# A change to a kernel

A Trainium2 kernel in Tile. Each change is traced through the code before it is run; then its result is given, and at the end why.

## The inputs

From the reference program:

~~~python
D_MODEL = 1024
BATCH = 1
SEQ = 512
DEPTH = 1
CHUNK = 64
N_PREV_CHUNKS = 8
BAND_CHUNKS = N_PREV_CHUNKS + 1
N_HEADS = 16
HEAD_DIM = 64
D_ATTN = N_HEADS * HEAD_DIM
D_CONV = D_MODEL
CONV_WIDTH = 3
MAX_REL = 256
D_FF = 4 * D_MODEL
N_BRANCHES = 2
EPS = 1e-6
NEG_INF = -1e30
DEPTH_2 = 2
F32 = jnp.float32
N_MIXERS = 4
GRID_W = 64
MEM_LEN = 256
NORM_EPS = 1e-6
ATT_HEADS = 16
ATT_KV_HEADS = 4
ATT_HEAD_DIM = D_MODEL // ATT_HEADS
ATT_Q_W = ATT_HEADS * ATT_HEAD_DIM
ATT_KV_W = ATT_KV_HEADS * ATT_HEAD_DIM
ROPE_THETA = 10000.0
WINDOW = 128
ATT_BLOCK = 128
NA_ROWS_MAX = 8
NA_COLS = 16
NA_QCOLS = 16
NA_KCOLS = NA_QCOLS + NA_COLS
X_HEADS = 4
X_HEAD_DIM = 128
X_W = X_HEADS * X_HEAD_DIM
HG_KEY_DIM = 128
HG_HEADS = D_MODEL // HG_KEY_DIM
HG_VAL_DIM = D_MODEL // HG_HEADS
HG_W = HG_HEADS * HG_KEY_DIM
HG_CHUNK = 16
SSM_INNER = 2 * D_MODEL
SSM_HEAD_DIM = 64
SSM_HEADS = SSM_INNER // SSM_HEAD_DIM
SSM_GROUPS = 8
SSM_HEADS_PER_GROUP = SSM_HEADS // SSM_GROUPS
def setup_inputs(seed=0):
    out = dict(first_inputs(seed))
    for name, value in second_inputs(seed + 1).items():
        if name != "x":
            out[name + "_2"] = value
    return out
def setup_inputs(seed=0):
    import zlib
    import numpy as np
    out = dict(_drawn_inputs(seed))
    spreads = {}
    factors = {'q_norm_g': 8.0,
     'k_norm_g': 8.0,
     'conv_b': 4.901,
     'b_gate': 8.0,
     'mem_norm_g_2': 4.602,
     'a_sink_2': 8.0,
     'b_lb_logits_2': 60.632,
     'ffn_conv_b_2': 4.283,
     'b_norm_g_2': 8.0}
    for name, (base, spread) in spreads.items():
        noise = np.random.default_rng([zlib.crc32(name.encode()), seed]).standard_normal(out[name].shape)
        drawn = base * np.exp(spread * noise) if base else spread * noise
        out[name] = jnp.asarray(drawn.astype(out[name].dtype))
    for name, factor in factors.items():
        out[name] = (out[name] * factor).astype(out[name].dtype)
    return out
~~~

## The kernel

This version passes the check below. Parts that the changes do not touch are left out, as marked.

~~~python
import math
from contextlib import ExitStack
import numpy as np
import concourse.bacc as bacc
import concourse.bass as bass
import concourse.tile as tile
from concourse import mybir
F32 = mybir.dt.float32
F32R = mybir.dt.float32r
I32 = mybir.dt.int32
U32 = mybir.dt.uint32
AF = mybir.ActivationFunctionType
ALU = mybir.AluOpType
PSUM = bass.MemoryType.PSUM
# ... lines 15 to 23 stand in the diff
RSQRT_MAGIC = 1597463007.0
DFF1 = 4096
DFF2 = 2816
NF2 = DFF2 // P
_COLS = {}
def _col(name, n):
    first = max((b for _, b in _COLS.values()), default=0)
# ... lines 31 to 44 left out
class Kernel:
    def __init__(self, ctx, tc, dram, dbg=None, stages=3):
        self.tc = tc
        self.nc = tc.nc
        self.dram = dram
# ... lines 50 to 58 left out
        self.sp = pool("small", 6)
        self.pa = pool("acc", 4, space=PSUM)
        self.pq = pool("part", 4, space=PSUM)
    def nm(self, s):
        self.n += 1
        return f"{s}_{self.n}"
    def c(self, name, shape=(P, T), dt=F32):
# ... lines 66 to 82 stand in the diff
    def col(self, name, i=0, n=1):
        a, _ = _COLS[name]
        return self.cols[:, a + i : a + i + n]
    def dbg(self, name, tiles):
        if self.dbg_to is None or name not in self.dbg_to:
            return
        for i, t in enumerate(tiles):
# ... lines 90 to 102 stand in the diff
        lo = make(name + "l", (P, T), F32R)
        self.split_into(hi, lo, src, scale)
        return hi, lo
    def split_into(self, hi, lo, src, scale=None):
        nc = self.nc
        if scale is None:
# ... lines 109 to 113 left out
    def weights(self, src, n):
        nc = self.nc
        raw = self.wp.tile([P, 1024], F32, name=self.nm("wr"), tag="wr", bufs=3)
        hi = self.wp.tile([P, 1024], F32R, name=self.nm("wh"), tag="wh", bufs=2)
        lo = self.wp.tile([P, 1024], F32R, name=self.nm("wl"), tag="wl", bufs=2)
        nc.sync.dma_start(raw[:, :n], src)
        nc.scalar.copy(hi[:, :n], raw[:, :n])
        nc.vector.tensor_tensor(lo[:, :n], raw[:, :n], hi[:, :n].bitcast(F32), op=ALU.subtract)
        return hi, lo
    def mm3(self, out, wh, wl, xh, xl, first, last):
        nc = self.nc
        nc.tensor.matmul(out, wh, xh, start=first, stop=False)
        nc.tensor.matmul(out, wh, xl, start=False, stop=False)
        nc.tensor.matmul(out, wl, xh, start=False, stop=last)
    def proj_fm(self, w, oc, xs, evac, width=T):
        out = self.acc()[:, :width]
        nk = len(xs)
        groups = [8] * (nk // 8) + ([nk % 8] if nk % 8 else [])
        if nk == 12:
            groups = [6, 6]
        k = 0
        for g in groups:
            wh, wl = self.weights(w[oc, :, k : k + g, :].rearrange("p k c -> p (k c)"), g * P)
            for i in range(g):
                s = slice(i * P, i * P + P)
                self.mm3(out, wh[:, s], wl[:, s], xs[k][0], xs[k][1], k == 0, k == nk - 1)
                k += 1
        return evac(out)
    def proj_tm(self, w, g, xs, evac, ntok=4):
        outs = [self.acc() for _ in range(ntok)]
        for kk in range(4):
            wh, wl = self.weights(w[g, kk], 1024)
            for i in range(2):
                k = 2 * kk + i
                ws = slice(i * 512, i * 512 + 512)
                for t in range(ntok):
                    s = slice(t * P, t * P + P)
                    xh, xl = xs[k]
                    nc = self.nc
                    nc.tensor.matmul(outs[t], xh[:, s], wh[:, ws], start=k == 0, stop=False)
                    nc.tensor.matmul(outs[t], xl[:, s], wh[:, ws], start=False, stop=False)
                    nc.tensor.matmul(outs[t], xh[:, s], wl[:, ws], start=False, stop=k == KC - 1)
        for t in range(ntok):
            evac(t, outs[t])
# ... lines 158 to 161 left out
        for _ in range(3):
# ... lines 163 to 166 left out
    def sq_add(self, acc, src, width=T):
        nc = self.nc
        if acc is None:
            acc = self.c("sqs", (P, width))
            nc.scalar.activation(acc, src, AF.Square)
            return acc
        sq = self.e("sq", width)
        nc.scalar.activation(sq, src, AF.Square)
        nc.gpsimd.tensor_tensor(acc, acc, sq, op=ALU.add)
        return acc
# ... lines 177 to 183 stand in the diff
        nc.vector.tensor_scalar(v, cps[:, :nt], 1.0 / dim, EPS, op0=ALU.mult, op1=ALU.add)
        r = self.sp.tile([P, nt], F32, name=self.nm("rstd"), tag=f"rstd{nt}", bufs=4)
        self.rsqrt(r, v)
        if not row:
            return r, None
# ... lines 189 to 195 stand in the diff
        return r, rb
    def run(self):
# ... lines 198 to 202 left out
        self.gq = self.kp.tile([P, 1], F32, name="gq")
        nc.vector.tensor_scalar_mul(self.gq, self.col("q_g"), 0.125)
        h = self.block1()
        if self.stages >= 2:
            h = self.layer(h, 0)
        if self.stages >= 3:
# ... lines 209 to 214 stand in the diff
        hs = []
        acc = None
        for i in range(KC):
            t = self.e("x")
            nc.sync.dma_start(t, dram["x"][i])
# ... lines 220 to 228 stand in the diff
            tg = self.gate1(8 + i, hs, rowb)
            def evac(ps, tg=tg):
                o = self.c("mp")
# ... lines 232 to 239 stand in the diff
                o = self.e("mg")
                nc.vector.scalar_tensor_tensor(o, ga[i], 1.0, ps, op0=ALU.add, op1=ALU.mult)
                nc.gpsimd.tensor_tensor(o, o, part[i], op=ALU.add)
                return self.split(o, 0.5, "m")
            merged.append(self.proj_fm(dram["w_attn_proj"], i, yattn, evac))
        acc = None
        res, h2 = [], []
        for i in range(KC):
            t = self.c("xr")
            nc.sync.dma_start(t, dram["x"][i])
            def evac(ps, t=t, i=i):
                nc.vector.tensor_tensor(t, ps, t, op=ALU.add)
                return self.split(t, self.col("norm2_g", i), "g")
# ... lines 253 to 260 stand in the diff
            for j in range(8):
                def evac(ps):
                    t = self.e("u")
# ... lines 264 to 270 stand in the diff
                    nc.vector.tensor_tensor(res[i], ps, res[i], op=ALU.add)
# ... lines 272 to 281 stand in the diff
            return t
        return self.proj_fm(self.dram["w_gate"], j, hs, evac)
    def conv1(self, i, hs, rowb):
# ... lines 285 to 294 left out
        wc = lambda j: self.col("conv_w", 8 * j + i)
        nc.vector.tensor_scalar(y, cg, wc(2), self.col("conv_b", i), op0=ALU.mult, op1=ALU.add)
        nc.vector.scalar_tensor_tensor(y[:, 1:], cg[:, : T - 1], wc(1), y[:, 1:], op0=ALU.mult, op1=ALU.add)
        nc.vector.scalar_tensor_tensor(y[:, 2:], cg[:, : T - 2], wc(0), y[:, 2:], op0=ALU.mult, op1=ALU.add)
# ... lines 299 to 400 stand in the diff
        for i in range(KC):
            t = self.e("mem", 256)
            nc.sync.dma_start(t, dram["mem"][i])
            hl = self.c("mm", (P, 2, 256), F32R)
            self.split_into(hl[:, 0, :], hl[:, 1, :], t, self.col("mem_g", i))
            mem.append((hl[:, 0, :], hl[:, 1, :]))
            acc = self.sq_add(acc, t, 256)
        return mem, self.stats(acc, D, 256)
    def memory_kv(self, layer):
        nc, dram = self.nc, self.dram
        mem, (rcol, rowb) = self.memory()
        ks, vs = [], []
        for j in range(4):
            if j % 2 == 0:
                t2 = self.c("mk", (P, 2, 256))
            k = t2[:, j % 2, :]
            self.proj_fm(dram["w_mem_k"][layer], j, mem, lambda ps: nc.vector.tensor_tensor(k, ps, rowb, op=ALU.mult), 256)
# ... lines 418 to 459 stand in the diff
        nc, dram = self.nc, self.dram
        g = lambda n, i: self.col("norm_g", (4 * layer + n) * 8 + i)
        if layer == 0:
            self.kv = self.memory_kv(0)
        kv = self.kv
        us, acc = [], None
        for i in range(KC):
            us.append(self.split(h[i], g(0, i), "u"))
            acc = self.sq_add(acc, h[i])
# ... lines 469 to 487 stand in the diff
            vs.append(self.split(h[i], g(2, i), "v"))
            acc = self.sq_add(acc, h[i])
        if layer == 0:
            self.kv = self.memory_kv(1)
        _, rowb = self.stats(acc, D)
        ys = None
        for p, (j0, j1) in enumerate(((0, 8), (8, 15), (15, 22))):
            hid = [self.ffn_chunk(layer, j, vs, rowb) for j in range(j0, j1)]
# ... lines 496 to 513 left out
    def adds(self, ys, i):
        nc = self.nc
        def evac(ps):
            if ys is not None:
                nc.vector.tensor_tensor(ys[i], ps, ys[i], op=ALU.add)
                return ys[i]
            t = self.c("yo")
            nc.scalar.copy(t, ps)
            return t
        return evac
    def post(self, w, xs, h, gcol, part=None):
        nc = self.nc
        ys, acc = [], None
        for i in range(KC):
            ys.append(self.proj_fm(w, i, xs, self.adds(part, i)))
            acc = self.sq_add(acc, ys[i])
        _, rowb = self.stats(acc, D)
# ... lines 531 to 534 left out
    def ffn_chunk(self, layer, j, vs, rowb):
# ... lines 536 to 544 left out
        nc.scalar.activation(y, z, AF.Identity, scale=wc(1), bias=self.col("ffn_b", layer * NF2 + j))
# ... lines 546 to 549 left out
        nc.vector.tensor_scalar(s, s, 0.044715, 1.0, op0=ALU.mult, op1=ALU.add)
        nc.gpsimd.tensor_tensor(s, s, y, op=ALU.mult)
        nc.scalar.activation(s, s, AF.Tanh, scale=math.sqrt(2.0 / math.pi))
        nc.vector.scalar_tensor_tensor(y, s, 1.0, y, op0=ALU.add, op1=ALU.mult)
        def gated(ps):
# ... lines 555 to 586 stand in the diff
        cos = self.const("cos")[:, 64 * t : 64 * t + 64].unsqueeze(1)
        sin = self.const("sin")[:, 64 * t : 64 * t + 64].unsqueeze(1)
        a = self.e("ra").rearrange("p (h d) -> p h d", d=64)[:, :nh, :]
        b = self.e("rb").rearrange("p (h d) -> p h d", d=64)[:, :nh, :]
        nc.vector.tensor_tensor(a, sv, cos.to_broadcast([P, nh, 64]), op=ALU.mult)
        nc.gpsimd.tensor_tensor(b[:, :, 0:32], sv[:, :, 32:64], sin[:, :, 0:32].to_broadcast([P, nh, 32]), op=ALU.mult)
        nc.gpsimd.tensor_tensor(b[:, :, 32:64], sv[:, :, 0:32], sin[:, :, 32:64].to_broadcast([P, nh, 32]), op=ALU.mult)
        return a, b
    def pair2(self, pair, c, q, kT, kvt):
        nc = self.nc
        kh, kl = kT
        qh, ql = self.transposed(q, c * P, 0.125, "qT")
        j = pair // 2
        win = self.const("win")
        spans = [(max(i - 1, 0), min(i + 2, 4)) for i in range(4)]
        width = [(b - a) * P for a, b in spans]
        pts = []
        for a in range(2):
            head = 2 * pair + a
            r = slice(64 * a, 64 * a + 64)
            mx = self.small("mx", 4)
            s = self.scores(width)
            for i in range(4):
                k0, k1 = spans[i][0] * P, spans[i][1] * P
                w0 = k0 - (i - 1) * P
                qs = slice(i * P, i * P + P)
                ps = self.ps("S", "s")
# ... lines 614 to 617 left out
            sink = self.col("sink", head)
            nc.vector.tensor_scalar(mx, mx, sink, -1.0, op0=ALU.max, op1=ALU.mult)
            self.softmax(s, mx, sink)
            pts.append(self.transposed_probs(s, spans))
        out = self.ps("O", "o")
        for n, kb in enumerate((1, 0, 2, 3)):
            i0, i1 = max(kb - 1, 0) * P, min(kb + 2, 4) * P
            for a in range(2):
                vc = 256 + 64 * j
# ... lines 627 to 639 stand in the diff
            nc.vector.tensor_tensor(p0[:, s], lg(d, 0), tm[:, s], op=ALU.subtract)
            nc.vector.tensor_tensor(p1[:, s], lg(d, 1), tm[:, s], op=ALU.subtract)
        nc.scalar.activation(p0, p0, AF.Exp)
        nc.scalar.activation(p1, p1, AF.Exp)
        nc.vector.tensor_tensor(tm, p0, p1, op=ALU.add)
        nc.vector.reciprocal(tm, tm)
        nc.vector.tensor_tensor(p0, p0, tm, op=ALU.mult)
        nc.vector.tensor_tensor(p1, p1, tm, op=ALU.mult)
        nc.vector.tensor_tensor(lb, p0, p1, op=ALU.add)
# ... lines 649 to 667 stand in the diff
        nc.scalar.activation(s, s, AF.Exp, scale=-1.0)
        nc.scalar.activation(s, s, AF.Ln, bias=1.0)
        nc.scalar.activation(s, s, AF.Exp, scale=-1.0)
        nc.gpsimd.tensor_tensor(z, z, s, op=ALU.mult)
# ... lines 672 to 678 stand in the diff
        nc.scalar.activation(e, z, AF.Exp, scale=-1.0)
# ... lines 680 to 686 stand in the diff
        nc.gpsimd.tensor_tensor(z, z, l1, op=ALU.add)
        nc.scalar.activation(z, z, AF.Exp, scale=-1.0)
        nc.gpsimd.tensor_scalar_mul(z, z, self.oml[:, c : c + 1])
        fl = lambda a: a.rearrange("p n j -> p (n j)")
        nc.vector.tensor_tensor_scan(fl(lf), fl(self.reset), fl(lf), 0.0, op0=ALU.mult, op1=ALU.add)
        return lf, z
    def gla_head(self, hd, us, rowb, vt, v0):
        nc, dram = self.nc, self.dram
        w = dram["b_w_fm"]
        q = self.proj_fm(w, hd, us, lambda ps: self.silu(ps, rowb))
        bf, kf = self.proj_fm(w, 8 + hd, us, lambda ps: self.forget(ps, rowb, hd))
        bb, kb = self.proj_fm(w, 16 + hd, us, lambda ps: self.forget(ps, rowb, 8 + hd))
        blk = lambda a: a.rearrange("p (n j) -> p n j", j=32)
        r4 = lambda a: a.rearrange("p (n j) -> p n j", n=4)
# ... lines 701 to 707 stand in the diff
                nc.vector.tensor_tensor(blk(t), a, b, op=ALU.subtract)
# ... lines 709 to 717 stand in the diff
        up, dn = mids(B, bf[:, :, 16:17], "bm")
        mul = lambda eng, o, a, b: eng.tensor_tensor(o, a, b, op=ALU.mult)
        mul(nc.vector, up, up, q)
        mul(nc.gpsimd, dn, dn, kf)
        psf = self.ps("gF", "s")
# ... lines 723 to 729 stand in the diff
        cu, cd = mids(C, bb[:, :, 16:17], "cm")
        mul(nc.vector, cd, cd, q)
        mul(nc.gpsimd, cu, cu, kb)
        psb = self.ps("gB", "s")
        for j in range(4):
# ... lines 735 to 743 stand in the diff
        nc.vector.tensor_copy(dcol, psd[:, :4])
        for j in range(4):
            s = slice(j * P, j * P + P)
            nc.vector.scalar_tensor_tensor(sd[:, s], self.const("ident"), dcol[:, j : j + 1], sd[:, s], op0=ALU.mult, op1=ALU.add)
# ... lines 748 to 751 left out
        tf = self.small("tf", 16, tag="tot")
        tb = self.small("tb", 16, tag="tot")
        nc.scalar.activation(tf, bf[:, :, 32:33].rearrange("p n j -> p (n j)"), AF.Exp)
        nc.scalar.activation(tb, bb[:, :, 32:33].rearrange("p n j -> p (n j)"), AF.Exp)
        for lev in range(4):
# ... lines 757 to 763 stand in the diff
            mul(nc.gpsimd, v(kd)[:, :, 1, :], v(kb)[:, :, 1, :], v(e_b)[:, :, 1, :])
            if lev < 2:
                ps = self.ps("gL", "s")
                for j in range(4):
                    s = slice(j * P, j * P + P)
                    nc.tensor.matmul(ps[:, s], kd[:, s], qd[:, s], start=True, stop=True)
                take(("m64", "m128")[lev], ps)
            elif lev == 2:
                ps = self.ps("gL", "s")
                for j in range(4):
# ... lines 774 to 780 stand in the diff
                for e in range(2):
                    ps = self.ps("gL", "s")
                    for jj in range(2):
# ... lines 784 to 790 stand in the diff
                tot = lambda a: a.rearrange("p (n e) -> p n e", e=2)
                bc = lambda a, e: tot(a)[:, :, e : e + 1].to_broadcast([P, n, half])
# ... lines 793 to 802 left out
        for j in range(4):
            vs = vt[j][:, v0 : v0 + P]
# ... lines 805 to 807 left out
            nc.tensor.matmul(out[:, (1 - e) * 256 : (1 - e) * 256 + 256], vs, s512[e][:, jj * 256 : jj * 256 + 256],
                             start=j == 0, stop=False, skip_group_check=True)
            nc.tensor.matmul(out[:, t : t + P], vs, s256[:, s], start=False, stop=False, skip_group_check=True)
            nc.tensor.matmul(out[:, s], vs, sd[:, s], start=False, stop=j == 3, skip_group_check=True)
        o = self.e("go")
# ... lines 813 to 819 stand in the diff
        nc.scalar.activation(lr, lr, AF.Ln)
        nc.scalar.activation(lr, lr, AF.Exp, scale=-0.5)
        mul(nc.vector, o, o, lr)
        gate = self.proj_fm(w, 24 + hd, us, lambda ps: self.silu(ps, rowb))
        mul(nc.gpsimd, o, o, gate)
        return self.split(o, self.col("b_norm_g", hd), "og")
def _fm(w):
    K, N = w.shape
    return w.reshape(K // P, P, N // P, P).transpose(2, 1, 0, 3)
# ... lines 829 to 834 stand in the diff
    c = np.zeros((P, NCONST), np.float32)
# ... lines 836 to 838 left out
    put("ident", np.eye(P, dtype=np.float32))
# ... lines 840 to 851 left out
    put("mb", (p // 32 == t // 32) & (t < p))
    return c
def _host(i):
    f = lambda n: np.asarray(i[n], np.float32) if np.asarray(i[n]).dtype != np.float32 else np.asarray(i[n])
    a = {}
# ... lines 857 to 863 stand in the diff
    a["w_attn_proj"] = _fm(f("w_attn_proj"))
# ... lines 865 to 867 left out
    a["w_down"] = np.stack([_fm(wd[1024 * j : 1024 * j + 1024]) for j in range(4)])
    wm = f("w_mem_kv_2")
# ... lines 870 to 876 stand in the diff
    a["b_w_tm"] = _tm(wb[:, 1024:2048])
    a["b_w_fm"] = _fm(np.concatenate([wb[:, :1024], wb[:, 2048:5120]], 1))
    a["b_w_xq"] = _fm(wb[:, 5120:])
    a["b_w_out"] = _fm(f("b_w_out_2")[0])
    a["ffn_w_in"] = np.stack([_fm(w) for w in f("ffn_w_in_2")])
# ... lines 882 to 894 left out
    put("k_g", np.tile(f("k_norm_g"), 2)[:, None])
# ... lines 896 to 905 left out
def build(arrays, dbg=None, stages=3):
    nc = bacc.Bacc("TRN2", target_bir_lowering=False, num_devices=1)
    dram = {n: nc.dram_tensor("in_" + n, v.shape, F32, kind="ExternalInput").ap() for n, v in arrays.items()}
# ... lines 909 to 920 left out
~~~

## The check

Each version is built for the chip and then run in the instruction-level simulator with its race detector on. The run must end, and the outputs must be finite and agree with the reference within bounds. A version can fail by a data race, a semaphore race, a deadlock, NaN or inf, wrong values, a read of memory that it has not written, or a refusal by the build. The simulator fills memory that was never written with NaN and refuses most reads of bytes that still belong to an earlier tile. Tile gives a tile its slot at its first write; tiles of one tag take their slots in the order in which the code first writes them, while other ready work may be reordered; a deadlock over slots is found when the kernel is built.

## Change 1, to the kernel above

~~~diff
--- before.py
+++ after.py
@@ -15,9 +15,9 @@
 P = 128
 T = 512
 D = 1024
-NC = 55
-NE = 10
-NW = 13
+NC = 44
+NE = 9
+NW = 14
 KC = 8
 EPS = 1e-6
 NEG = -1e30
@@ -66,17 +66,14 @@
         return self.cp.tile(list(shape), dt, name=self.nm(name), tag="c")
     def e(self, name, width=T):
         return self.ep.tile([P, width], F32, name=self.nm(name), tag="e")
-    def w(self, name, shape=(P, T), dt=F32, tag="w", bufs=None):
-        if tag == "w":
-            bufs = NW
-        return self.xp.tile(list(shape), dt, name=self.nm(name), tag=tag, bufs=bufs)
+    def w(self, name, tag, shape=(P, T), dt=F32):
+        return self.xp.tile(list(shape), dt, name=self.nm(name), tag=tag, bufs=self.bufs[tag])
     def small(self, name, n, dt=F32, tag="s"):
         return self.sp.tile([P, n], dt, name=self.nm(name), tag=f"{tag}{n}")
     def acc(self, name="acc"):
         return self.pa.tile([P, T], F32, name=self.nm(name), tag="acc")
     def ps(self, name, tag="s"):
-        bufs = {"s": 2, "t": 1, "o": 1}[tag]
-        return self.pq.tile([P, T], F32, name=self.nm(name), tag="p" + tag, bufs=bufs)
+        return self.pq.tile([P, T], F32, name=self.nm(name), tag="p" + tag, bufs={"s": 3, "o": 1}[tag])
     def const(self, name):
         a, b = _CO[name]
         return self.consts[:, a:b]
@@ -90,13 +87,16 @@
             shape = list(t.shape)
             d = self.nc.dram_tensor(f"dbg_{name}_{i}", shape, F32, kind="ExternalOutput").ap()
             self.nc.sync.dma_start(d, t.bitcast(F32) if t.dtype == F32R else t)
-    def phase(self, name):
+    def phase(self, name, **bufs):
         if self.xctx is not None:
             self.xctx.close()
         self.xctx = self.xp = None
         if name is not None:
+            self.bufs = bufs
             self.xctx = ExitStack()
             self.xp = self.xctx.enter_context(self.tc.tile_pool(name=name, bufs=1))
+    def hid(self, name, shape, dt):
+        return self.w(name, "hid", shape, dt)
     def split(self, src, scale=None, name="x", make=None):
         make = make or self.c
         hi = make(name + "h", (P, T), F32R)
@@ -177,7 +177,7 @@
     def stats(self, sqsum, dim, width=T, row=True):
         nc = self.nc
         nt = width // P
-        cps = self.ps("st", "t")
+        cps = self.ps("st")
         for t in range(nt):
             nc.tensor.matmul(cps[:, t : t + 1], sqsum[:, t * P : t * P + P], self.const("ones")[:, 0:1], start=True, stop=True)
         v = self.small("v", nt)
@@ -189,7 +189,7 @@
         dg = self.e("diag", width)
         for t in range(nt):
             nc.vector.tensor_scalar_mul(dg[:, t * P : t * P + P], self.const("ident"), r[:, t : t + 1])
-        rps = self.ps("rps", "t")
+        rps = self.ps("rps")
         nc.tensor.matmul(rps[:, :width], self.const("ones"), dg, start=True, stop=True)
         rb = self.c("rowb", (P, width))
         nc.scalar.copy(rb, rps[:, :width])
@@ -209,6 +209,7 @@
             h = self.layer(h, 1)
         for i in range(KC):
             nc.sync.dma_start(self.dram["out"][i], h[i])
+        self.phase(None)
     def block1(self):
         nc, dram = self.nc, self.dram
         x = []
@@ -220,9 +221,6 @@
             hs.append(self.split(t, self.col("norm1_g", i), "h"))
             acc = self.sq_add(acc, t)
         rcol, rowb = self.stats(acc, D)
-        self.phase("attn1")
-        yattn = [None] * 8
-        self.attention1(0, hs, rcol, yattn)
         ycv = [self.conv1(i, hs, rowb) for i in range(KC)]
         part = []
         for i in range(KC):
@@ -232,8 +230,9 @@
                 nc.vector.scalar_tensor_tensor(o, tg, 1.0, ps, op0=ALU.add, op1=ALU.mult)
                 return o
             part.append(self.proj_fm(dram["w_conv_proj"], i, ycv, evac))
-        self.attention1(1, hs, rcol, yattn)
-        ga = [self.gate1(i, hs, rowb) for i in range(KC)]
+        self.phase("attn", tok=2, T=8, bias=2, sc=4, pt=3)
+        yattn = [self.unit1(i, hs, rcol) for i in range(8)]
+        ga = [self.gate1(i, hs, rowb, self.c) for i in range(KC)]
         merged = []
         for i in range(KC):
             def evac(ps, i=i):
@@ -253,8 +252,7 @@
             h2.append(self.proj_fm(dram["w_out"], i, merged, evac))
             res.append(t)
             acc = self.sq_add(acc, t)
-        self.dbg("xattn", res)
-        self.phase(None)
+        self.phase("up", hid=28)
         _, rowb = self.stats(acc, D)
         for part in range(4):
             us = []
@@ -264,7 +262,7 @@
                     nc.vector.scalar_tensor_tensor(t, ps, 0.0, rowb, op0=ALU.max, op1=ALU.mult)
                     s = self.e("us")
                     nc.scalar.activation(s, t, AF.Square)
-                    return self.split(s, None, "u")
+                    return self.split(s, None, "u", self.hid)
                 us.append(self.proj_fm(dram["w_up"], 8 * part + j, h2, evac))
             for i in range(KC):
                 def evac(ps, i=i):
@@ -272,10 +270,10 @@
                 self.proj_fm(dram["w_down"][part], i, us, evac)
         self.dbg("b1", res)
         return res
-    def gate1(self, j, hs, rowb):
+    def gate1(self, j, hs, rowb, make=None):
         nc = self.nc
         def evac(ps):
-            t = self.c("gt")
+            t = (make or self.e)("gt")
             nc.vector.tensor_tensor(t, ps, rowb, op=ALU.mult)
             nc.vector.tensor_scalar(t, t, self.col("b_gate", j), 0.5, op0=ALU.add, op1=ALU.mult)
             nc.scalar.activation(t, t, AF.Tanh)
@@ -299,102 +297,108 @@
         bg = self.proj_fm(w, i, hs, scaled)
         nc.gpsimd.tensor_tensor(y, y, bg, op=ALU.mult)
         return self.split(y, None, "yc")
-    def tok_scaled(self, outs, rcol, name):
+    def tok_scaled(self, outs, rcol, name, tag=None):
         nc = self.nc
         def evac(t, ps):
-            o = self.c(name)
+            o = self.c(name) if tag is None else self.w(name, tag)
             nc.scalar.activation(o, ps, AF.Copy, scale=rcol[:, t : t + 1])
             outs.append(o)
         return evac
-    def attention1(self, g, hs, rcol, yattn):
-        nc, dram = self.nc, self.dram
-        q, k, v = [], [], []
-        self.proj_tm(dram["w_in_tm"], g, hs, self.tok_scaled(q, rcol, "q"))
-        self.proj_tm(dram["w_in_tm"], 2 + g, hs, self.tok_scaled(k, rcol, "k"))
-        self.proj_tm(dram["w_in_tm"], 4 + g, hs, self.tok_scaled(v, rcol, "v"))
-        ssq = self.sp.tile([P, 64], F32, name=self.nm("ssq"), tag="ssq", bufs=2)
-        for n, t in enumerate(q + k):
-            sq = self.e("qsq")
-            nc.gpsimd.tensor_tensor(sq, t, t, op=ALU.mult)
-            nc.vector.tensor_reduce(ssq[:, 8 * n : 8 * n + 8], sq.rearrange("p (h d) -> p h d", d=64), axis=mybir.AxisListType.X, op=ALU.add)
+    def proj_unit(self, w, g, xs, rcol):
+        nc = self.nc
+        outs = [self.acc() for _ in range(4)]
+        for kk in range(4):
+            wh, wl = self.weights(w[g, kk], 768)
+            for i in range(2):
+                k = 2 * kk + i
+                xh, xl = xs[k]
+                ws = slice(i * 384, i * 384 + 384)
+                for t in range(4):
+                    s = slice(t * P, t * P + P)
+                    o = outs[t][:, :384]
+                    nc.tensor.matmul(o, xh[:, s], wh[:, ws], start=k == 0, stop=False)
+                    nc.tensor.matmul(o, xl[:, s], wh[:, ws], start=False, stop=False)
+                    nc.tensor.matmul(o, xh[:, s], wl[:, ws], start=False, stop=k == KC - 1)
+        tok = self.w("tok", "tok", (P, 4, 384))
+        for t in range(4):
+            nc.scalar.activation(tok[:, t, :], outs[t][:, :384], AF.Copy, scale=rcol[:, t : t + 1])
+        return tok
+    def wt(self, name, shape, dt):
+        return self.w(name, "T", shape, dt)
+    def transposed(self, toks, scale, name):
+        nc = self.nc
+        ps = self.ps("tr")
+        for t in range(4):
+            nc.tensor.transpose(ps[:, t * P : t * P + P], toks[t], self.const("ident"))
+        return self.split(ps, scale, name, self.wt)
+    def unit1(self, pair, hs, rcol):
+        nc = self.nc
+        tok = self.proj_unit(self.dram["w_qkv"], pair, hs, rcol)
+        ssq = self.small("ssq", 16)
+        for t in range(4):
+            sq = self.e("qsq", 256)
+            nc.gpsimd.tensor_tensor(sq, tok[:, t, :256], tok[:, t, :256], op=ALU.mult)
+            nc.vector.tensor_reduce(ssq[:, 4 * t : 4 * t + 4], sq.rearrange("p (h d) -> p h d", d=64), axis=mybir.AxisListType.X, op=ALU.add)
         nc.vector.tensor_scalar(ssq, ssq, 1.0 / 64, EPS, op0=ALU.mult, op1=ALU.add)
-        rs = self.sp.tile([P, 64], F32, name=self.nm("qkr"), tag="qkr", bufs=2)
+        rs = self.small("qkr", 16)
         self.rsqrt(rs, ssq)
-        for n, t in enumerate(q + k):
-            tv = t.rearrange("p (h d) -> p h d", d=64)
-            nc.vector.tensor_tensor(tv, tv, rs[:, 8 * n : 8 * n + 8].unsqueeze(2).to_broadcast([P, 8, 64]), op=ALU.mult)
-        for c in range(4):
-            yattn[4 * g + c] = self.pair1(4 * g + c, c, q, k, v)
-    def transposed(self, toks, c0, scale, name, make=None):
-        nc = self.nc
-        ps = self.ps("tr", "t")
         for t in range(4):
-            nc.tensor.transpose(ps[:, t * P : t * P + P], toks[t][:, c0 : c0 + P], self.const("ident"))
-        return self.split(ps, scale, name, make or self.wt)
-    def wt(self, name, shape, dt):
-        return self.w(name, shape, dt, "T", 6)
-    def pair1(self, pair, c, q, k, v):
-        nc = self.nc
-        qh, ql = self.transposed(q, c * P, self.gq, "qT")
-        kh, kl = self.transposed(k, c * P, self.col("k_g"), "kT")
-        width = [P, 2 * P, 3 * P, 4 * P]
+            tv = tok[:, t, :256].rearrange("p (h d) -> p h d", d=64)
+            nc.vector.tensor_tensor(tv, tv, rs[:, 4 * t : 4 * t + 4].unsqueeze(2).to_broadcast([P, 4, 64]), op=ALU.mult)
+        qT = self.transposed([tok[:, t, 0:P] for t in range(4)], self.gq, "qT")
+        kT = self.transposed([tok[:, t, P : 2 * P] for t in range(4)], self.col("k_g"), "kT")
         pts = []
         for a in range(2):
-            head = 2 * pair + a
-            r = slice(64 * a, 64 * a + 64)
-            bias = self.w("bias", tag="bias", bufs=2)
-            nc.sync.dma_start(bias, self.dram["rel"][head])
+            bias = self.w("bias", "bias")
+            nc.sync.dma_start(bias, self.dram["rel"][2 * pair + a])
             nc.gpsimd.memset(bias[0:64, 448:512], NEG)
-            s = self.scores(width)
-            mx = self.small("mx", 4)
+            pt = self.w("pt", "pt", (P, 13 * P))
             for i in range(4):
-                n = width[i]
-                qs = slice(i * P, i * P + P)
-                ps = self.ps("S", "s")
-                self.mm3(ps[:, :n], qh[r, qs], ql[r, qs], kh[r, :n], kl[r, :n], True, True)
-                nc.vector.tensor_tensor_reduce(
-                    out=s[i], in0=ps[:, :n], in1=bias[:, 512 - n :], scale=1.0, scalar=NEG,
-                    op0=ALU.add, op1=ALU.max, accum_out=mx[:, i : i + 1])
-            nc.vector.tensor_scalar_mul(mx, mx, -1.0)
-            self.softmax(s, mx)
-            pts.append(self.transposed_probs(s, [(0, i + 1) for i in range(4)]))
+                n = P * (i + 1)
+                self.probs(qT, kT, a, i, 0, n, bias[:, 512 - n :], None, pt, i * P, 3 * P)
+            pts.append(pt)
         out = self.ps("O", "o")
         for kb in range(4):
             for a in range(2):
-                vc = c * P + 64 * a
-                nc.tensor.matmul(out[64 * a : 64 * a + 64, kb * P :], v[kb][:, vc : vc + 64], pts[a][kb],
-                                 start=kb == 0, stop=kb == 3)
+                nc.tensor.matmul(out[64 * a : 64 * a + 64, kb * P :], tok[:, kb, 256 + 64 * a : 320 + 64 * a],
+                                 pts[a][:, 4 * kb * P : (3 * kb + 4) * P], start=kb == 0, stop=kb == 3)
         return self.split(out, None, "ya")
-    def scores(self, width):
-        s = self.w("sc", (P, 1280), tag="sc", bufs=4)
-        o = np.cumsum([0] + width)
-        return [s[:, o[i] : o[i + 1]] for i in range(4)]
-    def softmax(self, s, mx, sink=None):
-        nc = self.nc
-        den = self.small("den", 4)
-        for i in range(4):
-            nc.scalar.activation(s[i], s[i], AF.Exp, bias=mx[:, i : i + 1], accum_out=den[:, i : i + 1])
+    def probs(self, qT, kT, a, i, k0, k1, bias, sink, pt, first, step):
+        nc = self.nc
+        n = k1 - k0
+        r = slice(64 * a, 64 * a + 64)
+        qs = slice(i * P, i * P + P)
+        ps = self.ps("S")[:, :n]
+        self.mm3(ps, qT[0][r, qs], qT[1][r, qs], kT[0][r, k0:k1], kT[1][r, k0:k1], True, True)
+        s = self.w("sc", "sc")[:, :n]
+        mx = self.small("mx", 1)
+        nc.vector.tensor_tensor_reduce(out=s, in0=ps, in1=bias, scale=1.0, scalar=NEG, op0=ALU.add, op1=ALU.max, accum_out=mx)
+        if sink is None:
+            nc.vector.tensor_scalar_mul(mx, mx, -1.0)
+        else:
+            nc.vector.tensor_scalar(mx, mx, sink, -1.0, op0=ALU.max, op1=ALU.mult)
+        den = self.small("den", 1)
+        nc.scalar.activation(s, s, AF.Exp, bias=mx, accum_out=den)
         if sink is not None:
-            sk = self.small("sk", 4)
+            sk = self.small("sk", 1)
             nc.scalar.activation(sk, mx, AF.Exp, bias=sink)
             nc.vector.tensor_tensor(den, den, sk, op=ALU.add)
         nc.vector.reciprocal(den, den)
-        for i in range(4):
-            nc.gpsimd.tensor_scalar_mul(s[i], s[i], den[:, i : i + 1])
-    def transposed_probs(self, s, spans):
-        nc = self.nc
-        see = [[i for i in range(4) if spans[i][0] <= kb < spans[i][1]] for kb in range(4)]
-        pt = self.scores([len(x) * P for x in see])
-        for kb in range(4):
-            ps = self.ps("PT", "t")
-            for n, i in enumerate(see[kb]):
-                o = (kb - spans[i][0]) * P
-                nc.tensor.transpose(ps[:, n * P : n * P + P], s[i][:, o : o + P], self.const("ident"))
-            if kb % 2 == 0:
-                nc.scalar.copy(pt[kb], ps[:, : len(see[kb]) * P])
-            else:
-                nc.vector.tensor_copy(pt[kb], ps[:, : len(see[kb]) * P])
-        return pt
+        nc.vector.tensor_scalar_mul(s, s, den)
+        pT = self.ps("PT")
+        for m in range(n // P):
+            nc.tensor.transpose(pT[:, m * P : m * P + P], s[:, m * P : m * P + P], self.const("ident"))
+        nb = n // P
+        src = pT[:, :n].rearrange("p (m q) -> p m q", q=P)
+        if nb > 1:
+            dst = pt[:, first : first + (nb - 1) * (step + 0) + P]
+            dst = bass.AP(tensor=pt.tensor, offset=pt.offset + first, ap=[list(pt.ap[0]), [step, nb], [1, P]])
+        else:
+            dst = pt[:, first : first + P].unsqueeze(1)
+        if i in (0, 3):
+            nc.scalar.copy(dst, src)
+        else:
+            nc.vector.tensor_copy(dst, src)
     def memory(self):
         nc, dram = self.nc, self.dram
         mem, acc = [], None
@@ -418,42 +422,33 @@
             ks.append(k)
         self.proj_tm(dram["w_mem_v"], layer, mem, self.tok_scaled(vs, rcol, "mv"), 2)
         return ks, vs
-    def xproj(self, w, us, rowb):
-        nc = self.nc
-        xq = []
-        def evac(ps):
-            t = self.w("xq", tag="T", bufs=6)
-            nc.vector.tensor_tensor(t, ps, rowb, op=ALU.mult)
-            return t
-        for j in range(4):
-            xq.append(self.proj_fm(w, j, us, evac))
-        return xq
-    def cross(self, xq, mem_kv):
+    def cross(self, w, us, rowb, mem_kv, tag):
         nc = self.nc
         ks, vs = mem_kv
         sc = 128 ** -0.5
         outs = []
         for hd in range(4):
-            mx = self.small("mx", 4)
-            den = self.small("den", 4)
-            s = self.scores([256] * 4)
+            xq = self.w("xq", tag)
+            self.proj_fm(w, hd, us, lambda ps: nc.vector.tensor_tensor(xq, ps, rowb, op=ALU.mult))
+            pt = [self.w("xp", tag) for _ in range(2)]
             for i in range(4):
-                ps = self.ps("xS", "s")
-                nc.tensor.matmul(ps[:, :256], xq[hd][:, i * P : i * P + P], ks[hd], start=True, stop=True)
-                nc.vector.tensor_reduce(mx[:, i : i + 1], ps[:, :256], axis=mybir.AxisListType.X, op=ALU.max)
-                nc.vector.tensor_scalar_mul(mx[:, i : i + 1], mx[:, i : i + 1], -sc)
-                nc.scalar.activation(s[i], ps[:, :256], AF.Exp, scale=sc, bias=mx[:, i : i + 1], accum_out=den[:, i : i + 1])
-            nc.vector.reciprocal(den, den)
-            for i in range(4):
-                nc.gpsimd.tensor_scalar_mul(s[i], s[i], den[:, i : i + 1])
+                mx, den = self.small("mx", 1), self.small("den", 1)
+                ps = self.ps("xS")[:, :256]
+                nc.tensor.matmul(ps, xq[:, i * P : i * P + P], ks[hd], start=True, stop=True)
+                nc.vector.tensor_reduce(mx, ps, axis=mybir.AxisListType.X, op=ALU.max)
+                nc.vector.tensor_scalar_mul(mx, mx, -sc)
+                s = self.e("xs", 256)
+                nc.scalar.activation(s, ps, AF.Exp, scale=sc, bias=mx, accum_out=den)
+                nc.vector.reciprocal(den, den)
+                nc.vector.tensor_scalar_mul(s, s, den)
+                pT = self.ps("xT")
+                for m in range(2):
+                    nc.tensor.transpose(pT[:, m * P : m * P + P], s[:, m * P : m * P + P], self.const("ident"))
+                for m in range(2):
+                    nc.scalar.copy(pt[m][:, i * P : i * P + P], pT[:, m * P : m * P + P])
             out = self.ps("xO", "o")
-            for mb in range(2):
-                ps = self.ps("xT", "t")
-                for i in range(4):
-                    nc.tensor.transpose(ps[:, i * P : i * P + P], s[i][:, mb * P : mb * P + P], self.const("ident"))
-                t = self.e("xpt")
-                nc.scalar.copy(t, ps)
-                nc.tensor.matmul(out, vs[mb][:, hd * P : hd * P + P], t, start=mb == 0, stop=mb == 1)
+            for m in range(2):
+                nc.tensor.matmul(out, vs[m][:, hd * P : hd * P + P], pt[m], start=m == 0, stop=m == 1)
             outs.append(self.split(out, None, "xo"))
         return outs
     def layer(self, h, layer):
@@ -469,19 +464,17 @@
         r = self.stats(acc, D)
         spill = self.spill(h, layer)
         if layer == 0:
-            self.phase("window")
+            self.phase("window", xq=5, tok=2, T=6, sc=4, pt=3)
             cat = self.window(us, r, kv)
             w_out = dram["a_w_out"]
         else:
-            self.phase("gla")
-            cat = self.hgrn(us, r)
-            self.phase("cross")
-            cat += self.cross(self.xproj(dram["b_w_xq"], us, r[1]), kv)
+            self.phase("gla", const=1, pad=4, f=6, w=NW, vt=4)
+            cat = self.hgrn(us, r, kv)
             w_out = dram["b_w_out"]
         h = self.reload(spill)
         self.dbg(f"cat{layer}", [c[0] for c in cat])
         h = self.post(w_out, cat, h, lambda i: g(1, i))
-        self.phase(None)
+        self.phase("ffn", hid=28)
         self.dbg(f"mix{layer}", h)
         vs, acc = [], None
         for i in range(KC):
@@ -555,32 +548,51 @@
             u = self.e("up")
             nc.vector.tensor_tensor(u, ps, rowb, op=ALU.mult)
             nc.gpsimd.tensor_tensor(u, u, y, op=ALU.mult)
-            return self.split(u, 0.5, "hid")
+            return self.split(u, 0.5, "hid", self.hid)
         return self.proj_fm(w, NF2 + j, vs, gated)
     def window(self, us, r, kv):
         nc, dram = self.nc, self.dram
         rcol, rowb = r
-        kvt = []
-        self.proj_tm(dram["a_w_tm"], 2, us, self.tok_scaled(kvt, rcol, "kv"))
-        cross = self.cross(self.xproj(dram["a_w_xq"], us, rowb), kv)
+        cross = self.cross(dram["a_w_xq"], us, rowb, kv, "xq")
         outs = []
-        for g in range(2):
-            q, kt = [], []
-            self.proj_tm(dram["a_w_tm"], g, us, self.tok_scaled(q, rcol, "q"))
-            for t in range(4):
-                d = self.e("kd")[:, :256]
-                dv = d.rearrange("p (h e d) -> p h e d", e=2, d=64)
-                tmp = self.rope_tok(kvt[t][:, 128 * g : 128 * g + 128], 2, t)
-                for e in range(2):
-                    nc.vector.tensor_tensor(dv[:, :, e, :], tmp[0], tmp[1], op=ALU.add)
-                kt.append(d)
-            kT = [self.transposed(kt, j * P, None, "kT", self.c) for j in range(2)]
-            for t in range(4):
-                tmp = self.rope_tok(q[t], 8, t)
-                nc.vector.tensor_tensor(q[t].rearrange("p (h d) -> p h d", d=64), tmp[0], tmp[1], op=ALU.add)
-            for c in range(4):
-                outs.append(self.pair2(4 * g + c, c, q, kT[c // 2], kvt))
+        for g in range(4):
+            outs += self.unit2(g, us, rcol)
         return outs + cross
+    def unit2(self, g, us, rcol):
+        nc = self.nc
+        tok = self.proj_unit(self.dram["a_w_qkv"], g, us, rcol)
+        kd = []
+        for t in range(4):
+            a, b = self.rope_tok(tok[:, t, :320], 5, t)
+            tv = tok[:, t, :256].rearrange("p (h d) -> p h d", d=64)
+            nc.vector.tensor_tensor(tv, a[:, :4], b[:, :4], op=ALU.add)
+            d = self.e("kd", 128)
+            for e in range(2):
+                nc.vector.tensor_tensor(d[:, 64 * e : 64 * e + 64], a[:, 4], b[:, 4], op=ALU.add)
+            kd.append(d)
+        kT = self.transposed(kd, None, "kT")
+        win = self.const("win")
+        outs = []
+        for c in range(2):
+            qT = self.transposed([tok[:, t, c * P : c * P + P] for t in range(4)], 0.125, "qT")
+            pts = []
+            for a in range(2):
+                pt = self.w("pt", "pt", (P, 4 * 384))
+                for i in range(4):
+                    b0, b1 = max(i - 1, 0), min(i + 2, 4)
+                    w0 = (b0 - i + 1) * P
+                    self.probs(qT, kT, a, i, b0 * P, b1 * P, win[:, w0 : w0 + (b1 - b0) * P], self.col("sink", 4 * g + 2 * c + a),
+                               pt, b0 * 384 + (i - b0 + 1) * P, 256)
+                pts.append(pt)
+            out = self.ps("O", "o")
+            for n, kb in enumerate((1, 0, 2, 3)):
+                i0, i1 = max(kb - 1, 0), min(kb + 2, 4)
+                o = kb * 384 + (i0 - kb + 1) * P
+                for a in range(2):
+                    nc.tensor.matmul(out[64 * a : 64 * a + 64, i0 * P : i1 * P], tok[:, kb, 320:384], pts[a][:, o : o + (i1 - i0) * P],
+                                     start=n == 0, stop=n == 3, skip_group_check=True)
+            outs.append(self.split(out, None, "ya"))
+        return outs
     def rope_tok(self, src, nh, t):
         nc = self.nc
         sv = src.rearrange("p (h d) -> p h d", d=64)
@@ -627,13 +639,12 @@
                 nc.tensor.matmul(out[64 * a : 64 * a + 64, i0:i1], kvt[kb][:, vc : vc + 64], pts[a][kb],
                                  start=n == 0, stop=n == 3, skip_group_check=True)
         return self.split(out, None, "ya")
-    def hgrn(self, us, r):
+    def hgrn(self, us, r, kv):
         nc, dram = self.nc, self.dram
         rcol, rowb = r
         lg = lambda d, l: self.col("lb", (2 * d + l) * 8, 8)
         p0, p1, tm = self.small("p0", 16, tag="lb"), self.small("p1", 16, tag="lb"), self.small("tm", 16, tag="lb")
-        lb = self.w("lb", (P, 16), tag="lb")
-        oml = self.w("oml", (P, 16), tag="oml")
+        lb, oml = self.small("lbs", 16, tag="lb"), self.small("oml", 16, tag="lb")
         for d in range(2):
             s = slice(8 * d, 8 * d + 8)
             nc.vector.tensor_tensor(tm[:, s], lg(d, 0), lg(d, 1), op=ALU.max)
@@ -649,19 +660,20 @@
         nc.vector.tensor_tensor(lb, lb, p0, op=ALU.subtract)
         nc.vector.tensor_scalar(oml, lb, -1.0, 1.0, op0=ALU.mult, op1=ALU.add)
         self.lb, self.oml = lb, oml
-        self.reset = self.w("reset", (P, 16, 33), tag="reset")
+        self.reset = self.w("reset", "const", (P, 16, 33))
         nc.gpsimd.memset(self.reset, 1.0)
         nc.gpsimd.memset(self.reset[:, :, 0:1], 0.0)
+        cross = self.cross(dram["b_w_xq"], us, rowb, kv, "w")
         outs = []
         for hd in range(8):
             if hd % 4 == 0:
                 vt = []
-                self.proj_tm(dram["b_w_tm"], hd // 4, us, self.tok_scaled(vt, rcol, "v"))
+                self.proj_tm(dram["b_w_tm"], hd // 4, us, self.tok_scaled(vt, rcol, "v", "vt"))
             outs.append(self.gla_head(hd, us, rowb, vt, (hd % 4) * P))
-        return outs
+        return outs + cross
     def silu(self, ps, rowb):
         nc = self.nc
-        z = self.c("sz")
+        z = self.w("sz", "f")
         nc.vector.tensor_tensor(z, ps, rowb, op=ALU.mult)
         s = self.e("ss")
         nc.gpsimd.tensor_scalar_max(s, z, -44.0)
@@ -672,7 +684,7 @@
         return z
     def forget(self, ps, rowb, c):
         nc = self.nc
-        z = self.c("fz")
+        z = self.w("fz", "f")
         nc.vector.tensor_tensor(z, ps, rowb, op=ALU.mult)
         nc.gpsimd.tensor_scalar_max(z, z, -44.0)
         e = self.e("fe")
@@ -680,7 +692,7 @@
         l1 = self.e("l1")
         nc.scalar.activation(l1, e, AF.Ln, bias=1.0)
         nc.scalar.activation(e, e, AF.Ln, scale=self.lb[:, c : c + 1], bias=1.0)
-        lf = self.w("lf", (P, 16, 33), tag="pad", bufs=4)
+        lf = self.w("lf", "pad", (P, 16, 33))
         nc.gpsimd.memset(lf[:, :, 0:1], 0.0)
         b = lambda a: a.rearrange("p (n j) -> p n j", j=32)
         nc.vector.tensor_tensor(lf[:, :, 1:], b(e), b(l1), op=ALU.subtract)
@@ -701,7 +713,7 @@
         full = [P, 16, 32]
         B, C = bf[:, :, 1:33], bb[:, :, 0:32]
         def decay(a, b, name):
-            t = self.w(name)
+            t = self.w(name, "w")
             if b is None:
                 nc.scalar.activation(blk(t), a, AF.Exp)
             else:
@@ -709,9 +721,9 @@
                 nc.scalar.activation(t, t, AF.Exp)
             return t
         def mids(x, m, name):
-            d = self.w(name)
+            d = self.w(name, "w")
             nc.vector.tensor_tensor(blk(d), x, m.to_broadcast(full), op=ALU.subtract)
-            up = self.w(name + "u")
+            up = self.w(name + "u", "w")
             nc.scalar.activation(up, d, AF.Exp)
             nc.scalar.activation(d, d, AF.Exp, scale=-1.0)
             return up, d
@@ -723,7 +735,7 @@
         for j in range(4):
             s = slice(j * P, j * P + P)
             nc.tensor.matmul(psf[:, s], dn[:, s], up[:, s], start=True, stop=True)
-        sd = self.w("sd")
+        sd = self.w("sd", "w")
         nc.scalar.copy(sd, psf)
         def take(mask, ps):
             nc.vector.copy_predicated(r4(sd), self.const(mask).bitcast(U32).unsqueeze(1).to_broadcast([P, 4, P]), r4(ps))
@@ -735,9 +747,9 @@
             s = slice(j * P, j * P + P)
             nc.tensor.matmul(psb[:, s], cu[:, s], cd[:, s], start=True, stop=True)
         take("mb", psb)
-        dg = self.w("dg")
+        dg = self.w("dg", "w")
         mul(nc.gpsimd, dg, q, kb)
-        psd = self.ps("gD", "t")
+        psd = self.ps("gD")
         for j in range(4):
             nc.tensor.matmul(psd[:, j : j + 1], dg[:, j * P : j * P + P], self.const("ones")[:, 0:1], start=True, stop=True)
         dcol = self.small("dcol", 4)
@@ -757,7 +769,7 @@
             half = 32 << lev
             n = T // (2 * half)
             v = lambda a: a.rearrange("p (n e j) -> p n e j", e=2, j=half)
-            qd, kd = self.w("qd"), self.w("kd")
+            qd, kd = self.w("qd", "w"), self.w("kd", "w")
             mul(nc.vector, v(qd)[:, :, 1, :], v(q)[:, :, 1, :], v(i_f)[:, :, 1, :])
             mul(nc.gpsimd, v(qd)[:, :, 0, :], v(q)[:, :, 0, :], v(i_b)[:, :, 0, :])
             mul(nc.vector, v(kd)[:, :, 0, :], v(kf)[:, :, 0, :], v(e_f)[:, :, 0, :])
@@ -774,7 +786,7 @@
                     s = slice(j * P, j * P + P)
                     t = (j ^ 1) * P
                     nc.tensor.matmul(ps[:, s], kd[:, s], qd[:, t : t + P], start=True, stop=True)
-                s256 = self.w("s256")
+                s256 = self.w("s256", "w")
                 nc.scalar.copy(s256, ps)
             else:
                 s512 = []
@@ -784,7 +796,7 @@
                         j = 2 * e + jj
                         nc.tensor.matmul(ps[:, jj * 256 : jj * 256 + 256], kd[:, j * P : j * P + P],
                                          qd[:, (1 - e) * 256 : (1 - e) * 256 + 256], start=True, stop=True)
-                    t = self.w("s512")
+                    t = self.w("s512", "w")
                     nc.scalar.copy(t, ps)
                     s512.append(t)
             if lev < 3:
@@ -813,7 +825,7 @@
         nc.scalar.copy(o, out)
         sq = self.e("gsq")
         nc.scalar.activation(sq, out, AF.Square)
-        psn = self.ps("gN", "t")
+        psn = self.ps("gN")
         nc.tensor.matmul(psn, self.const("ones"), sq, start=True, stop=True)
         lr = self.e("glr")
         nc.vector.tensor_scalar(lr, psn, 1.0 / P, EPS, op0=ALU.mult, op1=ALU.add)
@@ -829,6 +841,10 @@
 def _tm(w):
     K, N = w.shape
     return w.reshape(4, 2, P, N // 512, 512).transpose(3, 0, 2, 1, 4).reshape(N // 512, 4, P, 1024)
+def _units(parts):
+    w = np.concatenate(parts, 2)
+    n = w.shape[1]
+    return w.reshape(4, 2, P, n, 384).transpose(3, 0, 2, 1, 4).reshape(n, 4, P, 768)
 def _fcol(v):
     return v.reshape(-1, P).T
 def _constants():
@@ -857,7 +873,7 @@
     a["x"] = f("x")[0].T.reshape(KC, P, T)
     a["mem"] = f("mem_2")[0].T.reshape(KC, P, 256)
     w_in = f("w_in")
-    a["w_in_tm"] = _tm(w_in[:, :3072])
+    a["w_qkv"] = _units([w_in[:, 1024 * j : 1024 * j + 1024].reshape(D, 8, P) for j in range(3)])
     a["w_in_fm"] = _fm(w_in[:, 3072:])
     a["w_gate"] = _fm(f("w_gate"))
     a["w_conv_proj"] = _fm(f("w_conv_proj"))
@@ -870,7 +886,7 @@
     a["w_mem_k"] = np.stack([_fm(wm[l, :, :512]) for l in range(2)])
     a["w_mem_v"] = np.concatenate([_tm(wm[l, :, 512:]) for l in range(2)])
     wa = f("a_w_in_2")[0]
-    a["a_w_tm"] = _tm(wa[:, :1536])
+    a["a_w_qkv"] = _units([wa[:, :1024].reshape(D, 4, 256), wa[:, 1024:1280].reshape(D, 4, 64), wa[:, 1280:1536].reshape(D, 4, 64)])
     a["a_w_xq"] = _fm(wa[:, 1536:])
     a["a_w_out"] = _fm(f("a_w_out_2")[0])
     wb = f("b_w_in_2")[0]
~~~

### Trace

1. The hunks in diff order.
   - Constants: `NC` 55 to 44, `NE` 10 to 9, `NW` 13 to 14.
   - `w` takes its buffer count from `self.bufs[tag]`; `ps` has tag s with 3 slots and o with 1, and t is gone. `phase` takes counts; `hid` is new.
   - `stats` moves its two PSUM tiles to tag s. `run` closes the last phase.
   - `block1`: all eight attention units now follow the convolution; `ga` uses `self.c`; the up phase has `hid=28`. `gate1` defaults to `self.e`.
   - `proj_unit`, `unit1` and `probs` replace `attention1`, `pair1`, `softmax` and `transposed_probs`.
   - `cross` uses one tag for xq and xp. `layer` sets new phases. `window` and `unit2` are new.
   - `hgrn`: cross moves inside, and lb/oml move to the small pool. The `gla_head` helpers get tags.
   - Host: `_units`, `w_qkv`, `a_w_qkv`.

2. Host layout. `_units` concatenates three (1024, 8, 128) parts to (1024, 8, 384), then gives (8, 4, 128, 768). `weights(w[g, kk], 768)` reads [128, 768], and half i is columns 384i to 384i+384, matching `ws`. For `a_w_qkv` the widths 256 + 64 + 64 also give 384. `tok[:, t, :320]` is then four query heads and one key head, and `tok[:, kb, 320:384]` is the value. The layout agrees.

3. Probability scatter in `unit1`: `first = i * P`, step 3P. Block m of row i lands at (i + 3m)P. The read `4 * kb * P : (3 * kb + 4) * P` covers, for kb=0, blocks 0 to 3 (i = 0..3); for kb=1, blocks 4 to 6 (i = 1..3); for kb=3, block 12 alone. The writes are i=0: 0; i=1: 1, 4; i=2: 2, 5, 8; i=3: 3, 6, 9, 12. Each read block is written, and 13P suffices. The later dimension steps inside a row: the last write ends at column 1664, the row's end.

4. The scatter in `unit2`: first = b0·384 + (i−b0+1)·128, step 256. Block kb of row i lands at 384kb + (i−kb+1)·128. For i=0: 128, then 384. For i=2 (b0=1): 640, 896, 1152. For i=3 (b0=2): 1024, 1280. The read for kb=3 starts at 1152 with 256 columns, which are i=2 and i=3. All are written.

5. PSUM accumulation of `out` in `unit2`. kb=1 goes first with `start` over columns 0:384. The Trainium skill's PSUM page says the first matmul clears the bits of the whole bank on its quadrants, so kb=2 overwrites columns 384:512 and adds on the rest. The heads a=0 and a=1 lie in different quadrants. In `unit1`, kb=0 covers all 512 columns. This closes.

6. PSUM space: 4 acc + 3 + 1 = 8 banks. `ps` tiles are copied out shortly after their writes, so three slots rotate. GpSimd gets no PSUM operand in the new lines: `nc.gpsimd.tensor_tensor(sq, ...)` reads `tok`.

7. SBUF space, largest phases. Base: c 44·2048 = 90112, e 9·2048 = 18432, weights 12288 + 8192 + 8192 = 28672; sum 137216. Attn: tok 12288, T 16384, bias 4096, sc 8192, pt 19968 = 60928, total 198144. Window: 10240 + 12288 + 12288 + 8192 + 18432 = 61440, total 198656. The old total in the gla phase was 161792 + 26624 + 8448 + 2112 + 128 = 199104, which fitted beside the same constants. The small pool loses 1024 bytes of ssq/qkr and gains a few narrow tags. No overflow follows.

8. Smaller tags. lb16: p0, p1, tm, lbs, oml are five of 6. e in `unit2`: four kd plus ra and rb, at most six of 9. T in window: kT 2 plus qT pairs, within 6. xq: three per head, within 5. Nothing stalls.

9. Tag c in `block1`, with 44 slots suggested by `NC` (the pool line itself is left out, but `NC` is that tag's evident count). Live tiles before `unit1`: `hs` is eight splits of hi and lo = 16; `rowb` 1; `ycv` 16; `part` 8 ("mp"). That is 41, which fits. After the conv projections `ycv` is freed, leaving 25.

10. `yattn = [self.unit1(...)...]`: each returns `self.split(out, None, "ya")` with the default `self.c`, two tiles, so 16 more: 41. None is read before `merged`. `hs` must stay, because `ga` projects from it; `rowb` stays because `gate1` multiplies by it; `part` stays until `merged`.

11. `ga = [self.gate1(i, hs, rowb, self.c) ...]` wants 8 more: 49 against 44. Is that a stall or only a wait? Slots 42 to 44 go to ga[0..2]. ga[3] needs a free c slot for its `tensor_tensor(t, ps, rowb, ...)`. The only candidates for release are `hs`, `rowb`, `part`, `yattn` and ga[0..2].

12. Can `hs` be released first? All its tiles are read by the matmuls of ga[7]. Those write an `acc` tile, and `self.pa` has 4 slots. ga[3], ga[4], ga[5] and ga[6] fill these four, each kept until its evacuation writes a c tile. ga[7] cannot get an acc slot until ga[3] evacuates, and ga[3] waits for c. One c slot more would have let ga[3] go, ga[7] take the fifth accumulation and `hs` retire; with 44 it is exactly one short.

13. Can `merged` run ahead to free `part`, `yattn` or `ga`? `merged[0]` needs an acc tile, which comes after ga[7]'s in the code order of that tag, and its split writes c tiles named later than ga[3..7]. Both orders block it. The loop of waits is closed: ga[3] evacuation → c slot → ga[7] matmuls → acc slot → ga[3] evacuation.

14. The old count as a check on the reckoning: in the second `attention1`, hs 16 + rowb 1 + part 8 + yattn 16 + q, k, v 12 = 53 of 55, and at `ga` 49 of 55. The old constant allowed what the new one does not; moving q, k and v into `tok` saved 12 tiles, but the 49 at the gates remains.

15. Later peaks of c: `post` holds cat 24, h 8, ys 8, sqs and rowb = 42, within 44; window holds us 16 + 24 = 40 once kv and rowb are done. Only the gates overrun.

16. Weighing: layouts, scatters, PSUM groups and space close. The overrun of tag c at `ga` holds on every schedule, because tag order fixes who may take a slot. Forecast: a slot deadlock found when the kernel is built; the remaining doubt is that the pool line for tag c is left out.

Verdict before the run: it deadlocks (chance of passing: 8 in 100).

### Result

The version deadlocked.

~~~text
DeadlockException: Deadlock detected!
Tile gt_899_4403 (needed by I-4404, InstTensorTensor from kernel.py::277) is waiting for a slot of tag 'c' of pool 'chunks' (bufs=44); all of that tag's slots are held by gt_884_4298, gt_889_4333, gt_894_4368, hh_10_101, hh_14_110, hh_18_119, hh_22_128, hh_26_137, hh_2_84, hh_30_146, hh_6_92, hl_11_102, hl_15_111, hl_19_120, hl_23_129, hl_27_138, hl_31_147, hl_3_85, hl_7_93, mp_193_1122, mp_203_1190, mp_213_1258, mp_223_1326, mp_233_1394, mp_243_1462, mp_253_1530, mp_263_1598, rowb_39_182, yah_339_1932, yah_416_2265, yah_493_2598, yah_570_2931, yah_647_3264, yah_724_3597, yah_801_3930, yah_878 [cut]
Tile acc_915_4512 (needed by I-4519, InstMatmult from kernel.py::125) is waiting for a slot of tag 'acc' of pool 'acc' (bufs=4); all of that tag's slots are held by acc_895_4372, acc_900_4407, acc_905_4442, acc_910_4477.
Tile wh_929_4587 (needed by I-4590, InstTensorCopy from kernel.py::120) is waiting for a slot of tag 'wh' of pool 'weights' (bufs=2); all of that tag's slots are held by wh_917_4514, wh_922_4549.
Tile wr_949_4700 (needed by I-4703, InstDMACopy from kernel.py::119) is waiting for a slot of tag 'wr' of pool 'weights' (bufs=3); all of that tag's slots are held by wr_928_4586, wr_935_4624, wr_942_4662.
If the tiles on a line above must be live at the same time, raise bufs= for their tag or give some of them another tag.
  line 933, in kernel: nc = build(arrays)
  line 926, in build: with tile.TileContext(nc) as tc:
~~~

## Trying a fix

Steps 11 and 12 found this. gt_899 is ga[3]; the printed part of the c line shows gt_884, gt_889 and gt_894 among the 44 holders before it is cut, and acc_915 is ga[7]. The gates need slots outside c; tag T's eight are idle after unit1.

~~~diff
--- before.py
+++ after.py
@@ -233,5 +233,5 @@
         self.phase("attn", tok=2, T=8, bias=2, sc=4, pt=3)
         yattn = [self.unit1(i, hs, rcol) for i in range(8)]
-        ga = [self.gate1(i, hs, rowb, self.c) for i in range(KC)]
+        ga = [self.gate1(i, hs, rowb, lambda name: self.w(name, "T")) for i in range(KC)]
         merged = []
         for i in range(KC):
~~~

Tag c stands at 41 during the gates, and the eight gates exactly fill T=8 once the last unit's transposes retire; nothing later in that phase writes T. hs then retires, so merged gets its slots. The phase stays open until merged has read ga, and space is unchanged. Later c peaks are 42 or less by the trace's count. The remaining risk is a fault in gla or window that the deadlock hid, since those parts have never been simulated. Chance of passing: 85 in 100.

The patched version passed the check.

The run confirms that the gates fit in tag `T` and that no second fault stood behind the deadlock; the patched version was not run on a chip. The patch cures the fault and keeps `NC = 44`. A gate's write may now wait until the last units release their `T` slots. "The gates need slots outside c" is too strong: by step 12, `NC = 45` would break the loop of waits. No run shows that version, and by step 7's sums its window phase would take 200704 bytes per partition, more than the old 199104 that are known to fit. "Never been simulated" holds only for the changed form.

## Why change 1 failed

The rule comes from the message and the order of the code: a tag deadlocks when all its slots are held and the release that the waiter needs lies behind the waiter itself. Here the last reader of `hs` is the eighth gate's projection, and it needs an accumulator that only an earlier gate's write to a `c` tile frees. Before the change the same eight gates took `c` slots too, but `NC` was 55, which had room for all 49.

On a chip. The build stops while the instructions are being ordered, so no program exists and nothing reaches a chip.

The trace in hindsight. The forecast was right. Steps 11 to 13 decided it, and "it is exactly one short" holds. Some counts are too high, which changes no verdict. Step 14 says "q, k, v 12 = 53 of 55", but the last `ya` pair is written after `q`, `k` and `v` were last read, so dependencies force at most 51 (14 of `yattn`). Its 49 at the gates is the plain sum of the tiles; the eighth gate is written after the last read of `hs`, so dependencies force at most 48. Step 9's 41 is 40 by the same reckoning, since the eighth `mp` is written after the last read of `ycv`; the 41 of step 10 is right. Steps 9 and 16 guessed the left-out pool line; the message's `bufs=44` settles that. Step 15's 42 and 40 also include tiles written after the last read of `cat` and of `us`; that they stay within 44 agrees with the patched version, which passed with 44. Step 1 calls `window` new, but the method was there before and only its body changed.

To carry over. When a change cuts a tag's slot count or gives the tag more tiles, count the tiles live together at each list that fills that tag. Where they exceed the slots, check whether the last reader of the tiles to be freed itself waits for the tile that lacks a slot, directly or through a second limited tag such as the PSUM accumulators here.
